# A change to a kernel

A Trainium2 kernel in raw Bass. Each change is traced through the code before it is run; then its result is given, and at the end why.

## The inputs

From the reference program:

~~~python
D_MODEL = 1024
BATCH = 1
SEQ = 256
DEPTH = 4
CTX_LEN = 256
GRID_W = 64
N_MIXERS = 4
QBLOCK = 128
ROPE_THETA = 10000.0
NORM_EPS = 1e-6
LN_EPS = 1e-5
N_MOD = 6
A_HEADS = 16
A_KV_HEADS = 4
A_HEAD_DIM = 64
B_HEADS = 8
B_HEAD_DIM = 64
C_HEADS = 4
C_KEY_DIM = D_MODEL // 2
C_VAL_DIM = D_MODEL
C_GATE_RANK = 16
C_GATE_NORMALIZER = 16.0
C_CHUNK = 64
D_HEADS = 16
D_HEAD_DIM = 64
WIN_R = 8
WIN_C = 16
FF_DIM = 2816
CONV_W = 3
DEEPNORM_ALPHA = (2 * DEPTH) ** 0.25
DEEPNORM_BETA = (8 * DEPTH) ** -0.25
kernel_name = "hybrid_diffusion_interleaved_block"
~~~

The reference program's inputs, by name, type and shape:

~~~text
x: float32 [1, 256, 1024]
c: float32 [1, 1024]
ctx: float32 [1, 256, 1024]
c_ctx: float32 [1024]
mod_w: float32 [4, 1024, 6144]
mod_b: float32 [4, 6144]
ln1_g: float32 [4, 1024]
ln1_b: float32 [4, 1024]
ffn_w_up: float32 [4, 1024, 5632]
ffn_conv_w: float32 [4, 3, 5632]
ffn_conv_b: float32 [4, 5632]
ffn_w_down: float32 [4, 2816, 1024]
ln2_g: float32 [4, 1024]
ln2_b: float32 [4, 1024]
a_w_qkv: float32 [1, 1024, 1536]
a_q_norm: float32 [1, 64]
a_k_norm: float32 [1, 64]
a_w_o: float32 [1, 1024, 1024]
b_w_qkv: float32 [1, 1024, 3072]
b_lambda_q1: float32 [1, 64]
b_lambda_k1: float32 [1, 64]
b_lambda_q2: float32 [1, 64]
b_lambda_k2: float32 [1, 64]
b_subln: float32 [1, 128]
b_w_o: float32 [1, 1024, 1024]
c_w_in: float32 [1, 1024, 3104]
c_w_gate_fwd: float32 [1, 16, 512]
c_b_gate_fwd: float32 [1, 512]
c_w_gate_bwd: float32 [1, 16, 512]
c_b_gate_bwd: float32 [1, 512]
c_norm: float32 [1, 256]
c_w_o: float32 [1, 1024, 1024]
d_w_qkv: float32 [1, 1024, 3072]
d_rpb: float32 [1, 16, 15, 31]
d_w_o: float32 [1, 1024, 1024]
~~~

## The kernel

This version passes the check below. Parts that the changes do not touch are left out, as marked.

~~~python
import math
from contextlib import ExitStack
import numpy as np
import concourse.bass as bass
import concourse.mybir as mybir
f32, f32r = mybir.dt.float32, mybir.dt.float32r
ACT, ALU = mybir.ActivationFunctionType, mybir.AluOpType
AX = mybir.AxisListType.X
P = 128
D, DEPTH = 1024, 4
CTX, LAT = 256, 256
T = CTX + LAT
DT = D // P
FF = 2816
FT = FF // P
GRID_W = 64
N_MOD = 6
A_HEADS, A_KV, B_HEADS, C_HEADS, D_HEADS, HD = 16, 4, 8, 4, 16, 64
C_KEY, C_VAL, C_RANK, C_NORMALIZER = 512, 1024, 16, 16.0
# ... lines 20 to 22 left out
SCALE = HD ** -0.5
LAM_INIT = 0.8 - 0.6 * math.exp(-0.3 * 1)
R_MODB, R_LN1G, R_LN1B, R_LN2G, R_LN2B, R_CB, R_CW = 0, 48, 56, 64, 72, 80, 124
R_LAYER = 256
K_ID, K_SWAP, K_ONES, K_HEAD, K_COS, K_SIN, K_EPS = 0, 128, 256, 384, 512, 768, 1024
K_N = 1032
SLOTS = 4
AHEAD = SLOTS - 1
# ... lines 31 to 33 left out
CH = 128
LEVELS = 7
REL, REL_AHEAD = 4, 2
# ... lines 37 to 39 left out
C_HV = C_VAL // C_HEADS
# ... lines 41 to 68 left out
    def up(self, ins, by=1):
# ... lines 70 to 78 left out
def make_plan(layers):
    slabs, owner, start = [], [], {}
# ... lines 81 to 85 left out
    for i in range(layers):
        start["qkv", i] = (len(slabs), len(owner))
        if i == 0:
            for ft in range(10):
                slabs.append(("f", "a_w_qkv", ft * P, 0, 8))
                owner.append("dve")
                slabs.extend(("mod", 0, 4 + m // 4, m % 4) for m in mods_after("qkv", ft))
            slabs.extend(("v", "a_w_qkv", 1280, q) for q in range(2))
            owner += ["dve"] * 2
        elif i == 1 or i == 3:
            name = "b_w_qkv" if i == 1 else "d_w_qkv"
            for ft in range(16):
                slabs.append(("f", name, ft * P, 0, 8))
                owner.append("act")
            for g in range(4):
# ... lines 101 to 115 stand in the diff
            owner.append("act")
            if i == 0:
                slabs.extend(("mod", 0, 4 + m // 4, m % 4) for m in mods_after("wo", dt))
        mods = [("mod", i + 1, m // 4, m % 4) for m in range(48)] if i + 1 < layers else []
        start["premod", i] = (len(slabs), len(owner))
        slabs.extend(mods[:PREMOD])
        start["up", i] = (len(slabs), len(owner))
        for j in range(FT):
            slabs.extend(("up", i, col) for col in (j * P, FF + j * P))
            owner += ["dve"] * 2
            slabs.extend(mods[PREMOD + 2 * j:PREMOD + 2 * j + 2])
        start["postmod", i] = (len(slabs), len(owner))
        slabs.extend(mods[PREMOD + 2 * FT:])
        start["down", i] = (len(slabs), len(owner))
        for dt in range(DT):
            for k0, nk in ((0, 8), (8, 8), (16, 6)):
                slabs.append(("down", i, dt * P, k0, nk))
            owner.append("act")
    freed, seen = [], {"act": 0, "dve": 0}
# ... lines 135 to 138 left out
def build_program(nc, a, layers=DEPTH, probe=None):
    slabs, freed, start = make_plan(layers)
    n_slabs = len(slabs)
    ctx = ExitStack()
    with ctx:
# ... lines 144 to 150 left out
        h_hi, h_lo = place("h_hi", [P, DT, T], f32r), place("h_lo", [P, DT, T], f32r)
# ... lines 152 to 189 left out
        qk = place("qk", [P, 16, T], at=at)
        v_tok = place("v_tok", [P, 4, D], at=at)
# ... lines 192 to 208 left out
        right = [place(f"right{s}", [P, LEVELS, 2 * CH], at=at) for s in range(2)]
        left = [place(f"left{s}", [P, LEVELS, 2 * CH], at=at) for s in range(2)]
# ... lines 211 to 213 left out
        cum = [place(f"cum{s}", [P, T], at=at) for s in range(2)]
        rel = [place(f"rel{s}", [P, 2 * CH], at=at) for s in range(REL)]
        q_dec = [place(f"q_dec{s}", [P, 2 * CH], at=at) for s in range(2)]
        start_dec = [place(f"start_dec{s}", [P, 2 * CH], at=at) for s in range(2)]
        k_endT, scores = place("k_endT", [P, CH], at=at), place("scores", [P, CH], at=at)
        state = [place(f"state{s}", [P, C_HV], at=at) for s in range(2)]
        zT = place("zT", [64, T], at=at)
        z_raw = place("z_raw", [P, DT, 64], at=z_at)
        z_hi, z_lo = place("z_hi", [P, DT, 64], f32r, at=z_at), place("z_lo", [P, DT, 64], f32r, at=z_at)
# ... lines 223 to 228 left out
        bank = [nc.alloc_psum_tensor(f"bank{b}", [P, NB], f32) for b in range(8)]
# ... lines 230 to 233 left out
        s_hi, s_lo, s_used = sem("slab_hi_ready"), sem("slab_lo_ready"), sem("slab_used")
        s_free = {"act": sem("group_freed_act"), "dve": sem("group_freed_dve")}
# ... lines 236 to 252 left out
        att = {}
        for i in (0, 1, 3):
            att[i] = {n: sem(f"{n}_{i}") for n in (
                "qk_ready", "swapped", "score_full", "biased", "context_copied", "negmax", "exped", "p_ready", "p_turned",
                "pt_ready", "pv_full", "o_hi", "o_lo")}
            if i < 2:
                att[i].update({n: sem(f"{n}_{i}") for n in ("squared_h", "ss_full", "rs_ready", "o_normed")})
        att[2] = {n: sem(f"gla_{n}") for n in (
# ... lines 261 to 309 left out
        def item_of(w):
            return w // 4, w // 2 % 2, slice(CTX * (w % 2), CTX * (w % 2) + 2 * CH)
        def chunk_of(c):
            hd, bwd, cols_w = item_of(c // 2)
            p = c % 2 ^ bwd
            return hd, bwd, p, slice(CH * p, CH * p + CH), slice(cols_w.start + CH * p, cols_w.start + CH * p + CH)
        def states(c):
            return 3 * (c // 4) + min(c % 4 + 1, 3)
        def half(ap, l, right_half):
            v = ap.rearrange("p (n h s) -> p n h s", h=2, s=64 >> l)
            return v[:, :, 1 if right_half else 0, :]
        @block.sync
        def _(sp):
# ... lines 323 to 325 left out
            def load(n):
# ... lines 327 to 330 left out
                dst = raw[n % SLOTS][:, 0:width(slabs[n])].rearrange("p (k c) -> p k c", k=nk)
                sp.dma_start(dst, source).then_inc(loaded[n % SLOTS], 16)
# ... lines 333 to 358 left out
        def _(act):
# ... lines 360 to 364 left out
            def split(n, it=0, per=0):
                if n >= n_slabs:
                    return
                slot = n % SLOTS
                act.wait_ge(loaded[slot], 16 * (n // SLOTS + 1) + 16 * (per // SLOTS) * it)
                if n >= SLOTS:
                    act.wait_ge(s_used, n - SLOTS + 1 + per * it)
                w = SLAB if per else width(slabs[n])
                nc.scalar.activation(whi[slot][:, 0:w], raw[slot][:, 0:w], ACT.Copy).then_inc(s_hi, 1)
            def make_h(st, c):
                cf = coef[st % 2]
                for k in range(DT):
# ... lines 377 to 386 left out
                    nc.scalar.activation(h_hi[:, k, c], res_t[k % 2][:, c], ACT.Copy).then_inc(s_hhi, 1)
            def residual(st, n, fg, per, c):
# ... lines 389 to 396 left out
                for dt in range(DT):
# ... lines 398 to 402 left out
                    act.wait_ge(s_used, n)
                    if dt == 0:
                        act.wait_ge(s_mod_in, mod_events(i, 1))
                    for s, cc in segs(c):
                        ins = nc.scalar.activation(
                            res_t[dt % 2][:, cc], bank[(fg + dt) % 4][:, cc], ACT.Identity,
                            bias=coef[st % 2][:, 5, dt:dt + 1],
                            scale=modT[i % 2][:, mod(st, 2) + dt, s:s + 1])
                    ins.then_inc(s_free["act"], 1)
# ... lines 412 to 421 left out
                nc.scalar.activation(rstd[:, c], rstd[:, c], ACT.Exp, scale=-0.5).then_inc(s_rstd, 1)
# ... lines 423 to 426 left out
            def qkv_norm_rope(n, fg):
                S = att[0]
                def roots(ft):
                    act.wait_ge(S["ss_full"], ft + 1)
                    if ft >= 2:
                        act.wait_ge(s_free["dve"], ft - 1)
                    root(rsa[ft % 2][:], bank[4][:], 1.0 / HD).then_inc(S["rs_ready"], 1)
                for ft in range(10):
                    split(n + AHEAD)
                    n += 1
                    act.wait_ge(s_used, n)
# ... lines 438 to 456 left out
            def qkv_plain(i, n, fg):
                S = att[i]
                for ft in range(16):
                    split(n + ft + AHEAD)
                    act.wait_ge(s_used, n + ft + 1)
                    dst, ps = qk[:, ft, :], bank[(fg + ft) % 4]
                    if i == 3 and ft < 8:
                        dst, source = mirrored(dst[:, CTX:T]), ps[:, CTX:T].rearrange("p (r c) -> p r c", c=GRID_W)
                    else:
                        source = ps[:]
                    nc.scalar.activation(dst, source, ACT.Identity,
                                         scale=SCALE if ft < 8 else 1.0).then_inc(s_free["act"], 1)
                for q in range(8):
                    split(n + 16 + q + AHEAD)
            def attention(i):
# ... lines 472 to 481 left out
                for u in range(len(U) + 6):
                    if u < len(U):
# ... lines 484 to 489 left out
                        for m in range(maps):
                            act.wait_ge(S["negmax"], maps * u + m + 1)
                            b = bank[(2 * u + m) % 4] if maps == 2 else bank[u % 4]
                            dst = (p1, p2)[m][u % 3]
# ... lines 494 to 509 left out
                    if w >= 0 and w % per_o == per_o - 1:
# ... lines 511 to 513 left out
                        if i == 1:
# ... lines 515 to 518 left out
                            nc.scalar.activation(h_hi[:, o, :], o32[:], ACT.Copy).then_inc(S["o_hi"], 1)
                        elif i == 0:
                            nc.scalar.activation(h_hi[:, o, :], bank[6 + o % 2][:], ACT.Copy).then_inc(S["o_hi"], 1)
# ... lines 522 to 524 left out
            def gate(S, u):
                b = 16 + C_HEADS * (u % 2) + u // 2
                act.wait_ge(S["gate_full"], u + 1)
                if u:
                    act.wait_ge(S["cum"], u)
                step.up(nc.scalar.activation(soft[:], bank[7][:], ACT.Abs, bias=small[:, b:b + 1]))
                act.wait_ge(s_act, step.n)
                step.up(nc.scalar.activation(soft[:], soft[:], ACT.Exp, scale=-1.0))
                act.wait_ge(s_act, step.n)
                nc.scalar.activation(soft[:], soft[:], ACT.Ln, bias=one).then_inc(S["gate_soft"], 1)
            def gla_tables():
                S = att[2]
                act.wait_ge(S["zeroed"], 1)
                act.dma_start(z_raw[:, :, 0:C_RANK], a["c_w_in"][0, :, 3072:3088].rearrange("(k p) c -> p k c", p=P)
                              ).then_inc(S["tables_in"], 16)
                act.dma_start(z_raw[:, :, 32:32 + C_RANK], a["c_w_in"][0, :, 3088:3104].rearrange("(k p) c -> p k c", p=P)
                              ).then_inc(S["tables_in"], 16)
# ... lines 542 to 586 stand in the diff
                        if c:
                            act.wait_ge(S["update_full"], states(c) - 1)
                        nc.scalar.activation(k_endT[:], bank[6][:, 0:CH], ACT.Copy).then_inc(S["k_endT"], 1)
                def head_squares(hd):
                    act.wait_ge(S["o_full"], 8 * hd + 8)
                    if hd:
                        act.wait_ge(S["o_lo"], 2 * hd)
                    nc.scalar.activation(o_head[0][:], bank[4][:], ACT.Copy).then_inc(S["o_copied_act"], 1)
                    act.wait_ge(S["o_copied_act"], hd + 1)
                    nc.scalar.activation(sq_head[0][:], o_head[0][:], ACT.Square)
                    act.wait_ge(S["o_copied_dve"], hd + 1)
                    nc.scalar.activation(sq_head[1][:], o_head[1][:], ACT.Square).then_inc(S["squared"], 1)
                def head_root(hd):
                    act.wait_ge(S["ss_full"], hd + 1)
                    root(rstd[:], bank[6][:], 1.0 / C_HV).then_inc(S["rs_ready"], 1)
                def head_hi(hd):
# ... lines 603 to 610 stand in the diff
                    key_end(2 * w)
                    if w + 1 < C_ITEMS:
                        decays(w + 1, 4, 8)
                    if w % 4 == 0 and w:
                        head_root(w // 4 - 1)
                    key_end(2 * w + 1)
                    if w + 2 < C_ITEMS:
                        decays(w + 2, 0, 4)
# ... lines 619 to 624 left out
            for n in range(AHEAD):
                split(n)
            act.wait_ge(s_lam_d, 1)
            nc.scalar.activation(small[:, 11:13], bank[5][:, 0:2], ACT.Exp).then_inc(s_lam_e, 1)
            act.wait_ge(s_cond_t, 1)
            nc.scalar.activation(cond[:].rearrange("p s k -> p (s k)"), bank[4][:, 0:16], ACT.Silu).then_inc(s_cond_a, 1)
# ... lines 631 to 636 left out
            for i in range(layers):
# ... lines 638 to 666 left out
                def two_tiles(it, first=False):
                    for u in range(2):
                        for k in range(2):
                            at_slab = n + per // 2 * u + k
                            split(at_slab + AHEAD, it, per)
                            act.wait_ge(s_used, at_slab + 1 + per * it)
                            tile = FT * k + u + 2 * it
                            nc.scalar.activation(
                                conv[k][u][:, c], bank[2 * u + k][:, c], ACT.Identity,
                                bias=prm[:, bass.ds(R_LAYER * i + R_CB + tile, 1)],
                                scale=prm[:, bass.ds(R_LAYER * i + R_CW + 2 * FT + tile, 1)]).then_inc(s_tap1, 1)
                            if k == 0:
                                act.wait_ge(s_free["dve"], freed[fg][1] + 2 * u + 4 * it)
                                nc.scalar.activation(conv[0][u][:, c], conv[0][u][:, c], ACT.Silu).then_inc(s_silu, 1)
# ... lines 681 to 692 left out
            for k in range(DT):
                act.wait_ge(s_xn, DT * 2 * layers + k + 1)
                g, b = gain(2 * layers)
                nc.scalar.activation(out_f[:, k, :], xn[:, k, CTX:T], ACT.Identity, bias=b[:, k:k + 1],
                                     scale=g[:, k:k + 1]).then_inc(s_outf, 1)
        @block.vector
        def _(dve):
# ... lines 700 to 703 left out
            def split(n, it=0, per=0):
                if n >= n_slabs:
                    return
                slot = n % SLOTS
                dve.wait_ge(s_hi, n + 1 + per * it)
                w = SLAB if per else width(slabs[n])
                nc.vector.tensor_tensor(wlo[slot][:, 0:w], raw[slot][:, 0:w], whi[slot][:, 0:w].bitcast(f32),
                                        ALU.subtract).then_inc(s_lo, 1)
            def mod_row_copy(group, n):
                dve.wait_ge(s_used, n + 1)
# ... lines 714 to 737 left out
            def scale_xn(st, k, c):
# ... lines 739 to 741 left out
                nc.vector.tensor_tensor(xn[:, k, c], xn[:, k, c], rstd[:, c], ALU.mult).then_inc(s_xn, 1)
# ... lines 743 to 751 left out
            def residual(st, n, fg, per, c):
# ... lines 753 to 757 left out
                for dt in range(DT):
# ... lines 759 to 761 left out
                    dve.wait_ge(s_free["act"], freed[fg + dt][1])
                    nc.vector.scalar_tensor_tensor(xn[:, dt, c], xn[:, dt, c], coef[st % 2][:, 4, dt:dt + 1],
                                                   res_t[dt % 2][:, c], ALU.mult, ALU.add).then_inc(s_y, 1)
                    if dt >= 2:
                        add_square(dt - 1)
                    for m in mods_after("wo", dt) if st == 0 else ():
                        split(n + AHEAD)
# ... lines 769 to 774 left out
                if st % 2 == 0 and st // 2 + 1 < layers:
                    for q in range(PREMOD):
                        split(n + q + AHEAD)
                dve.wait_ge(s_stats, st + 1)
                nc.vector.tensor_scalar(mean[:, c], LN_SUM[:, c], 1.0 / D, None, ALU.mult).then_inc(s_mean, 1)
                dve.wait_ge(s_mean, st + 1)
                link(nc.vector.scalar_tensor_tensor(acc_s[:, c], mean[:, c], -1.0, mean[:, c], ALU.mult, ALU.mult))
                link(nc.vector.scalar_tensor_tensor(acc_q[:, c], LN_SQ[:, c], 1.0 / D, acc_s[:, c], ALU.mult, ALU.add))
                nc.vector.tensor_scalar(acc_q[:, c], acc_q[:, c], 0.0, LN_EPS, ALU.max, ALU.add).then_inc(s_var, 1)
            def v_out(n, fg, groups):
# ... lines 785 to 795 stand in the diff
                    dve.wait_ge(S["qk_ready"], ft)
                nc.vector.tensor_tensor(tmp[:], ps, sin, ALU.mult)
                link(nc.vector.tensor_tensor(qk[:, ft, CTX:T], qk[:, ft, CTX:T], cos, ALU.mult))
                nc.vector.tensor_tensor(qk[:, ft, CTX:T], qk[:, ft, CTX:T], tmp[:], ALU.add).then_inc(S["qk_ready"], 1)
            def qkv_norm_rope(n, fg):
                S = att[0]
                def norm(ft):
                    dve.wait_ge(S["rs_ready"], ft + 1)
                    nc.vector.scalar_tensor_tensor(qk[:, ft, :], bank[(fg + ft) % 4][:],
                                                   small[:, 14:15] if ft < 8 else small[:, 1:2],
                                                   rsa[ft % 2][:], ALU.mult, ALU.mult).then_inc(s_free["dve"], 1)
                for ft in range(10):
                    split(n + AHEAD)
# ... lines 809 to 832 left out
            def attention(i):
# ... lines 834 to 836 left out
                def add_bias(u):
                    if u < len(U):
                        hd, s, q0 = U[u]
                        dve.wait_ge(S["score_full"], u + 1)
# ... lines 841 to 847 left out
                for u in range(len(U) + 6):
                    if u < len(U):
# ... lines 850 to 857 left out
                        else:
                            for m in range(maps):
                                dve.wait_ge(S["score_full"], maps * u + m + 1)
# ... lines 861 to 864 left out
                    if 0 <= w < len(U):
# ... lines 866 to 871 left out
                        if maps == 1:
                            nc.vector.tensor_scalar(p1[w % 3][:, 0:nk], p1[w % 3][:, 0:nk], r1, None,
                                                    ALU.mult).then_inc(S["p_ready"], 1)
                        else:
# ... lines 876 to 878 left out
                            nc.vector.scalar_tensor_tensor(p1[w % 3][:, 0:nk], p2[w % 3][:, 0:nk],
                                                           stat[:, 5, w:w + 1], p1[w % 3][:, 0:nk],
                                                           ALU.mult, ALU.add).then_inc(S["p_ready"], 1)
                    w = u - 5
                    if w >= 0 and w % per_o == per_o - 1:
                        o = w // per_o
                        c = slice(CTX, T) if i == 3 else slice(0, T)
                        if i == 1:
# ... lines 887 to 889 left out
                            nc.vector.scalar_tensor_tensor(o32[:], bank[6 + o % 2][:], small[:, 15:16], rsb[:],
                                                           ALU.mult, ALU.mult).then_inc(S["o_normed"], 1)
# ... lines 892 to 897 left out
            def gate(S, u):
                b = 16 + C_HEADS * (u % 2) + u // 2
                dve.wait_ge(S["gate_soft"], u + 1)
                if u:
                    dve.wait_ge(S["cum"], u)
                nc.vector.tensor_scalar(gate_min[:], bank[7][:], small[:, b:b + 1], 0.0, ALU.add,
                                        ALU.min).then_inc(S["gate_min"], 1)
            def gate_sums(S, u):
                bwd = u % 2
                if u >= 2:
                    dve.wait_ge(S["decay"], 16 * (u - 1))
                dve.wait_ge(S["gate_min"], u + 1)
                link(nc.vector.tensor_tensor(gate_min[:], gate_min[:], soft[:], ALU.subtract))
                for c in range(4):
                    v = slice(CH * c, CH * c + CH)
                    src_c, dst_c = gate_min[:, v], cum[u % 2][:, v]
                    if bwd:
# ... lines 915 to 955 stand in the diff
                        dve.wait_ge(S["scores"], c - 1)
                    for h, v in enumerate((slice(0, 4), slice(4, PLANES))):
                        ps = bank[2 * (c % 2) + h][:].rearrange("p (l i) -> p l i", l=4)
                        ins = nc.vector.tensor_tensor(masked[c % 2][:, v, :], ps[:, 0:v.stop - v.start, :],
                                                      same_block[:, v, :], ALU.mult)
                    ins.then_inc(S["masked"], 1)
                    dve.wait_ge(S["masked"], c + 1)
                    if c:
                        dve.wait_ge(S["o_full"], c)
                    nc.vector.tensor_reduce(scores[:], masked[c % 2][:].rearrange("p l i -> p i l"), AX,
                                            ALU.add).then_inc(S["scores"], 1)
                def next_state(c):
                    if c % 4 == 3:
                        return
                    hd, bwd, p, ci, cs = chunk_of(c)
                    dve.wait_ge(S["update_full"], states(c))
                    if c % 4 == 0:
                        nc.vector.tensor_copy(state[0][:], bank[7][:, 0:C_HV]).then_inc(S["state"], 1)
                    else:
                        dve.wait_ge(S["state"], states(c) - 1)
                        end = ci.start if bwd else ci.stop - 1
                        nc.vector.scalar_tensor_tensor(state[c % 4 % 2][:], state[(c % 4 - 1) % 2][:],
                                                       start_dec[c // 2 % 2][:, end:end + 1], bank[7][:, 0:C_HV],
                                                       ALU.mult, ALU.add).then_inc(S["state"], 1)
                def head_copy(hd):
                    dve.wait_ge(S["o_full"], 8 * hd + 8)
# ... lines 982 to 984 left out
                def head_gated(hd):
                    dve.wait_ge(S["rs_ready"], hd + 1)
                    for v in range(2):
                        nc.vector.scalar_tensor_tensor(o_head[v][:], o_head[v][:], small[:, 3 + v:4 + v], rstd[:],
                                                       ALU.mult, ALU.mult).then_inc(S["o_normed"], 1)
                    for v in range(2):
                        dve.wait_ge(S["o_normed"], 2 * hd + v + 1)
                        nc.vector.tensor_tensor(o_head[v][:], o_head[v][:], qk[:, 8 + 2 * hd + v, :],
                                                ALU.mult).then_inc(S["o_gated"], 1)
                def head_lo(hd):
                    for v in range(2):
# ... lines 996 to 1005 stand in the diff
                        gate(S, gates_at(w))
                    if w + 1 < C_ITEMS:
                        build(w + 1, 4, 8)
                    if gates_at(w):
                        gate_sums(S, gates_at(w))
                    next_state(2 * w)
                    add_levels(2 * w + 1)
                    if w + 2 < C_ITEMS:
                        build(w + 2, 0, 4)
# ... lines 1015 to 1028 left out
            nc.vector.tensor_tensor(small[0:HD, 10:11], small[0:HD, 7:8], small[0:HD, 8:9], ALU.mult).then_inc(s_lam_p, 1)
# ... lines 1030 to 1053 left out
            for i in range(layers):
# ... lines 1055 to 1077 left out
                def two_tiles(it, first=False):
                    for u in range(2):
                        for k in range(2):
                            at_slab = n + per // 2 * u + k
                            split(at_slab + AHEAD, it, per)
                            if per == 8 and u == 1 and k == 0:
                                dve.wait_ge(s_used, n + 4 + per * it)
# ... lines 1085 to 1091 left out
                            dst = conv[k][u][:, c].rearrange(runs, t=LAT)
                            nc.vector.scalar_tensor_tensor(dst[:, :, 1:LAT], ps[:, :, 0:LAT - 1], prm[:, bass.ds(w, 1)],
                                                           dst[:, :, 1:LAT], ALU.mult, ALU.add).then_inc(s_tap2, 1)
                            dve.wait_ge(s_tap2, 2 * FT * i + group + 1 + 4 * it)
                            nc.vector.scalar_tensor_tensor(dst[:, :, 0:LAT - 1], ps[:, :, 1:LAT],
                                                           prm[:, bass.ds(4 * FT + w, 1)],
                                                           dst[:, :, 0:LAT - 1], ALU.mult, ALU.add).then_inc(s_free["dve"], 1)
# ... lines 1099 to 1121 left out
        def _(pool):
# ... lines 1123 to 1131 left out
                for k in range(DT):
                    nc.gpsimd.tensor_tensor(xn[:, k, c], xn[:, k, c], mean[:, c], ALU.subtract).then_inc(s_cen, 1)
            def gla():
                S = att[2]
                nc.gpsimd.memset(z_raw[:], 0.0).then_inc(S["zeroed"], 1)
                for s in range(2):
                    nc.gpsimd.memset(right[s][:], 0.0)
# ... lines 1139 to 1145 stand in the diff
                    if j >= REL:
                        pool.wait_ge(S["k_dec"], j - REL + 1)
                        pool.wait_ge(S["q_dec"], j - REL + 1)
                    if w % 2 == 0 and l == 0:
                        pool.wait_ge(S["cum"], w // 2 + 1)
                    s = 64 >> min(l, 6)
                    n2 = 2 * s if l < LEVELS else CH
                    ref = (s if bwd else s - 1) if l < LEVELS else (0 if bwd else CH - 1)
                    v = cum[w // 2 % 2][:, cw].rearrange("p (n s) -> p n s", s=n2)
                    nc.gpsimd.tensor_tensor(rel[j % REL][:].rearrange("p (n s) -> p n s", s=n2), v,
                                            v[:, :, ref:ref + 1].broadcast_to([P, 2 * CH // n2, n2]),
                                            ALU.subtract).then_inc(S["rel"], 1)
                for l in range(REL_AHEAD):
                    relative(0, l)
                for w in range(C_ITEMS):
                    hd, bwd, cw = item_of(w)
                    for l in range(8):
# ... lines 1163 to 1165 left out
                        pool.wait_ge(S["decay"], j + 1)
                        if l < LEVELS:
                            if l == 0 and w >= 2:
                                pool.wait_ge(S["score_full"], 2 * w - 2)
                            dst = (right if bwd else left)[w % 2][:, l, :]
                            nc.gpsimd.tensor_tensor(half(dst, l, bwd), half(qk[:, 4 + hd, cw], l, bwd),
                                                    half(rel[j % REL][:], l, bwd), ALU.mult).then_inc(S["k_dec"], 1)
                        else:
                            if w >= 2:
                                pool.wait_ge(S["turned"], states(2 * w - 3))
                            nc.gpsimd.tensor_tensor(k_end[w % 2][:], qk[:, 4 + hd, cw], rel[j % REL][:],
                                                    ALU.mult).then_inc(S["k_dec"], 1)
            for i in range(layers):
# ... lines 1179 to 1188 left out
                with pool.Fori(0, FT // 2) as it:
                    for u in range(2):
                        pool.wait_ge(s_silu, FT * i + u + 1 + 2 * it)
                        pool.wait_ge(s_free["dve"], freed[fg][1] + 2 * u + 1 + 4 * it)
                        nc.gpsimd.tensor_tensor(g32[u][:, c], conv[0][u][:, c], conv[1][u][:, c],
                                                ALU.mult).then_inc(s_gmul, 1)
                residual(2 * i + 1, c)
        @block.tensor
        def _(pe):
            mm = nc.tensor.matmul
            def three(out, w_hi, w_lo, x_hi, x_lo, first, last, moving_w=False):
                for n, (w, x) in enumerate(((w_hi, x_hi), (w_hi, x_lo), (w_lo, x_hi))):
                    l, r = (x, w) if moving_w else (w, x)
                    ins = mm(out, l, r, start=first and n == 0, stop=last and n == 2)
                return ins
# ... lines 1204 to 1206 left out
            def project_pair(n, outs, x_hi, x_lo, c, ready):
                split_ready(n + 1)
                for k in range(DT):
                    pe.wait_ge(ready[0], ready[1] + k + 1)
                    for j in range(2):
# ... lines 1212 to 1214 left out
                        if k == DT - 1:
                            ins.then_inc(s_used, 1)
            def project(n, out, x_hi, x_lo, c, k0=0, nk=8, first=True, last=True, ready=None, it=0, per=0):
                split_ready(n, it, per)
                slot = n % SLOTS
                for k in range(nk):
                    if ready:
                        pe.wait_ge(ready[0], ready[1] + k0 + k + 1)
                    wc = slice(k * P, (k + 1) * P)
                    ins = three(out[:, c], whi[slot][:, wc], wlo[slot][:, wc], x_hi[:, k0 + k, c], x_lo[:, k0 + k, c],
                                first and k == 0, last and k == nk - 1)
                ins.then_inc(s_used, 1)
            def group_free(fg):
                if fg >= 4:
                    who, count = freed[fg - 4]
                    pe.wait_ge(s_free[who], count)
            def mod_slab(n, group, q, it=0, per=0):
# ... lines 1232 to 1239 left out
                ins.then_inc(s_used, 1)
# ... lines 1241 to 1256 left out
            def v_project(n, fg, groups, between=None):
                for g in range(groups):
                    split_ready(n + 1)
                    for tt in range(4):
                        if between and g == 0 and tt == 2:
                            between()
                        if tt % 2 == 0:
                            group_free(fg + tt // 2)
                        out = bank[(fg + tt // 2) % 4][:, 256 * (tt % 2):256 * (tt % 2) + 256]
                        for k in range(DT):
                            slot, wc = (n + k // 4) % SLOTS, slice(256 * (k % 4), 256 * (k % 4) + 256)
                            tc = slice(tt * P, tt * P + P)
                            ins = three(out, whi[slot][:, wc], wlo[slot][:, wc], h_hi[:, k, tc], h_lo[:, k, tc],
                                        k == 0, k == DT - 1, moving_w=True)
                            if tt == 3 and k % 4 == 3:
                                ins.then_inc(s_used, 1)
                    n, fg = n + 2, fg + 2
            def swapped(S, ft, ps):
                mm(ps, swap, qk[:, ft, CTX:T], start=True, stop=True).then_inc(S["swapped"], 1)
            def qkv_norm_rope(n, fg):
# ... lines 1277 to 1282 left out
                def turn(ft):
                    pe.wait_ge(s_free["dve"], freed[fg + ft][1])
# ... lines 1285 to 1318 left out
            def turn(S, ft, fg):
                pe.wait_ge(s_free["act"], freed[fg + ft][1])
# ... lines 1321 to 1323 left out
            def attention(i):
# ... lines 1325 to 1328 left out
                if i == 3:
                    n_last = freed[start["wo", i][1] - 9]
                    pe.wait_ge(s_free["act"], n_last[1])
# ... lines 1332 to 1336 left out
                pe.wait_ge(s_free["dve"], freed[start["wo", i][1] - 1][1])
                def score(u):
# ... lines 1339 to 1346 left out
                    for m in range(maps):
# ... lines 1348 to 1353 left out
                        mm(b[:, 0:nk], qk[r, qt, q0:q0 + P], keys, start=True, stop=True).then_inc(S["score_full"], 1)
                for u in range(-1, len(U) + 6):
# ... lines 1356 to 1374 left out
                    if u >= 4 and u % 2 == 0 and u - 4 < len(U):
# ... lines 1376 to 1383 left out
                        else:
                            r0 = HD * (hd % 2)
                            vh = hd // (A_HEADS // A_KV) if i == 0 else hd
                            out, vc = bank[6 + o % 2][r0:r0 + HD, CTX * s:CTX * s + 256], slice(HD * vh, HD * vh + HD)
                        kts = 2 if s == 0 else 4
                        for kt in range(kts):
                            ins = mm(out, v_tok[:, kt, vc], pt[p % 2][:, kt, :], start=kt == 0, stop=kt == kts - 1)
                        ins.then_inc(S["pv_full"], 1)
            def gate(S, u):
                if u:
                    pe.wait_ge(S["gate_soft"], u)
                    pe.wait_ge(S["gate_min"], u)
                if u >= 2:
                    pe.wait_ge(S["state"], states(4 * u - 7))
                rows_u = slice(32 * (u % 2), 32 * (u % 2) + C_RANK)
                mm(bank[7][:], w_gate[rows_u, CH * (u // 2):CH * (u // 2) + CH], zT[rows_u, :],
# ... lines 1400 to 1423 stand in the diff
                    hd, bwd, p, ci, cs = chunk_of(c)
                    w = c // 2
                    pe.wait_ge(S["q_dec"], 8 * w + LEVELS)
                    pe.wait_ge(S["k_dec"], 8 * w + LEVELS)
                    if c >= 2:
                        pe.wait_ge(S["masked"], c - 1)
                    ks, qs = (right, left) if bwd else (left, right)
                    out = bank[2 * (c % 2)]
                    for l in range(3):
                        n = CH >> l
                        for b in range(0, CH, n):
                            v = slice(ci.start + b, ci.start + b + n)
# ... lines 1436 to 1444 left out
                    ins.then_inc(S["score_full"], 1)
                def turn_keys(c):
                    hd, bwd, p, ci, cs = chunk_of(c)
                    w = c // 2
                    if c % 4 < 3:
                        pe.wait_ge(S["k_dec"], 8 * w + 8)
                        if c:
                            pe.wait_ge(S["k_endT"], states(c) - 1)
                        if c % 8 == 1 and hd:
                            pe.wait_ge(S["rs_ready"], hd)
                        nc.tensor.transpose(bank[6][:, 0:CH], k_end[w % 2][:, ci], ident).then_inc(S["turned"], 1)
                def chunk(c):
                    hd, bwd, p, ci, cs = chunk_of(c)
# ... lines 1458 to 1460 left out
                    pe.wait_ge(S["q_dec"], 8 * w + 8)
# ... lines 1462 to 1464 left out
                    if c % 4:
                        pe.wait_ge(S["state"], states(c - 1))
                    for v in range(2):
# ... lines 1468 to 1470 left out
                        if c % 4:
                            ins = mm(bank[4 + v][:, cs], state[(c % 4 - 1) % 2][:, vc], q_dec[w % 2][:, ci], start=False,
                                     stop=c % 8 == 7, skip_group_check=True)
                    ins.then_inc(S["o_full"], 1)
                    if c % 4 < 3:
                        pe.wait_ge(S["k_endT"], states(c))
                        if c:
                            pe.wait_ge(S["state"], states(c) - 1)
                        g = min(c // 4 + 2 + (c % 4 >= 2), C_UNITS)
                        pe.wait_ge(S["gate_soft"], g)
                        pe.wait_ge(S["gate_min"], g)
                        mm(bank[7][:, 0:C_HV], k_endT[:], vals, start=True, stop=True).then_inc(S["update_full"], 1)
                def squares_sum(hd, c):
                    pe.wait_ge(S["squared"], hd + 1)
                    pe.wait_ge(S["k_endT"], states(c))
                    for v in range(2):
# ... lines 1487 to 1495 stand in the diff
                    turn_keys(c)
                    if c + 1 < n_chunks:
                        levels(c + 1)
                    chunk(c)
                    if c % 8 == 0 and c:
                        squares_sum(c // 8 - 1, c)
                squares_sum(C_HEADS - 1, n_chunks - 1)
# ... lines 1503 to 1526 left out
            for i in range(layers):
# ... lines 1528 to 1557 left out
                def two_tiles(it, first=False):
                    for u in range(2):
                        at_slab = n + per // 2 * u
                        for k in range(2):
                            pe.wait_ge(s_free["dve"], freed[fg][1] - 4 + 2 * u + k + 4 * it)
# ... lines 1563 to 1627 left out
~~~

## The check

Each version is built for the chip and then run in the instruction-level simulator with its race detector on. The run must end, and the outputs must be finite and agree with the reference within bounds. A version can fail by a data race, a semaphore race, a deadlock, NaN or inf, wrong values, a read of memory that it has not written, or a refusal by the build. The simulator fills memory that was never written with NaN and refuses most reads of bytes that still belong to an earlier tile.

## Change 1, to the kernel above

~~~diff
--- before.py
+++ after.py
@@ -101,15 +101,12 @@
                 slabs.extend(("v", name, 2048 + 256 * g, q) for q in range(2))
                 owner += ["dve"] * 2
         else:
-            for ft in range(8):
-                slabs.append(("f", "c_w_in", ft * P, 0, 8))
+            for ft in range(16):
+                slabs.append(("f", "c_w_in", (2048 + ft * P) if ft < 8 else (ft - 8) * P, 0, 8))
                 owner.append("act")
             for g in range(4):
                 slabs.extend(("v", "c_w_in", 1024 + 256 * g, q) for q in range(2))
                 owner += ["dve"] * 2
-            for ft in range(8):
-                slabs.append(("f", "c_w_in", 2048 + ft * P, 0, 8))
-                owner.append("act")
         start["wo", i] = (len(slabs), len(owner))
         for dt in range(DT):
             slabs.append(("f", "abcd"[i] + "_w_o", dt * P, 0, 8))
@@ -542,45 +539,48 @@
                 act.dma_start(w_gate[0:C_RANK, :], a["c_w_gate_fwd"][0]).then_inc(S["tables_in"], 16)
                 act.dma_start(w_gate[32:32 + C_RANK, :], a["c_w_gate_bwd"][0]).then_inc(S["tables_in"], 16)
                 act.dma_start(same_block[:], a["k_blocks"]).then_inc(S["tables_in"], 16)
+            def decays(w, l0, l1):
+                S = att[2]
+                hd, bwd, cw = item_of(w)
+                for l in range(l0, l1):
+                    act.wait_ge(S["rel"], 8 * w + l + 1)
+                    r = rel[(8 * w + l) % REL]
+                    if l < LEVELS:
+                        for is_q in (1, 0):
+                            v = half(r[:], l, is_q ^ bwd)
+                            ins = nc.scalar.activation(v, v, ACT.Exp, scale=(1 if is_q else -1) / C_NORMALIZER)
+                    else:
+                        if w >= 2:
+                            act.wait_ge(S["state"], states(2 * w - 3))
+                        nc.scalar.activation(r[:], r[:], ACT.Exp, scale=-1 / C_NORMALIZER)
+                        ins = nc.scalar.activation(start_dec[w % 2][:], cum[w // 2 % 2][:, cw], ACT.Exp,
+                                                   scale=1 / C_NORMALIZER)
+                    ins.then_inc(S["decay"], 1)
             def qkv_gla(n, fg):
                 S = att[2]
-                for ft in range(8):
+                nc.scalar.preload_act_table_set("silu_and_others")
+                for ft in range(16):
                     split(n + ft + AHEAD)
                     act.wait_ge(s_used, n + ft + 1)
-                    nc.scalar.activation(qk[:, ft, :], bank[(fg + ft) % 4][:], ACT.Identity,
-                                         scale=CH ** -0.5 if ft < 4 else 1.0).then_inc(s_free["act"], 1)
-                    if ft == 3:
+                    if ft < 8:
+                        nc.scalar.activation(qk[:, 8 + ft, :], bank[(fg + ft) % 4][:], ACT.Silu).then_inc(s_free["act"], 1)
+                    else:
+                        nc.scalar.activation(qk[:, ft - 8, :], bank[(fg + ft) % 4][:], ACT.Identity,
+                                             scale=CH ** -0.5 if ft < 12 else 1.0).then_inc(s_free["act"], 1)
+                    if ft == 4:
                         act.wait_ge(S["tables_in"], 80)
                         nc.scalar.activation(z_hi[:], z_raw[:], ACT.Copy).then_inc(S["z_hi"], 1)
-                gate(S, 0)
-                gate(S, 1)
-                nc.scalar.preload_act_table_set("silu_and_others")
-                for q in range(8):
-                    split(n + 8 + q + AHEAD)
-                for ft in range(8):
-                    split(n + 16 + ft + AHEAD)
-                    act.wait_ge(s_used, n + 16 + ft + 1)
-                    nc.scalar.activation(qk[:, 8 + ft, :], bank[(fg + 16 + ft) % 4][:],
-                                         ACT.Silu).then_inc(s_free["act"], 1)
-                nc.scalar.preload_act_table_set("natural_log_exp_and_others")
+                    if ft == 8:
+                        nc.scalar.preload_act_table_set("natural_log_exp_and_others")
+                for g in range(4):
+                    for q in range(2):
+                        split(n + 16 + 2 * g + q + AHEAD)
+                    if g < 2:
+                        gate(S, g)
+                    else:
+                        decays(g - 2, 0, (8, 4)[g - 2])
             def gla():
                 S = att[2]
-                def decays(w, l0, l1):
-                    hd, bwd, cw = item_of(w)
-                    for l in range(l0, l1):
-                        act.wait_ge(S["rel"], 8 * w + l + 1)
-                        r = rel[(8 * w + l) % REL]
-                        if l < LEVELS:
-                            for is_q in (1, 0):
-                                v = half(r[:], l, is_q ^ bwd)
-                                ins = nc.scalar.activation(v, v, ACT.Exp, scale=(1 if is_q else -1) / C_NORMALIZER)
-                        else:
-                            if w >= 2:
-                                act.wait_ge(S["state"], states(2 * w - 3))
-                            nc.scalar.activation(r[:], r[:], ACT.Exp, scale=-1 / C_NORMALIZER)
-                            ins = nc.scalar.activation(start_dec[w % 2][:], cum[w // 2 % 2][:, cw], ACT.Exp,
-                                                       scale=1 / C_NORMALIZER)
-                        ins.then_inc(S["decay"], 1)
                 def key_end(c):
                     if c % 4 < 3:
                         act.wait_ge(S["turned"], states(c))
@@ -603,8 +603,6 @@
                     for v in range(2):
                         act.wait_ge(S["o_gated"], 2 * hd + v + 1)
                         nc.scalar.activation(h_hi[:, 2 * hd + v, :], o_head[v][:], ACT.Copy).then_inc(S["o_hi"], 1)
-                decays(0, 0, 8)
-                decays(1, 0, 4)
                 for w in range(C_ITEMS):
                     if gates_at(w):
                         gate(S, gates_at(w))
@@ -785,11 +783,13 @@
                 for g in range(groups):
                     for q in range(2):
                         split(n + 2 * g + q + AHEAD)
-                    dve.wait_ge(s_used, n + 2 * g + 2)
-                    for half in range(2):
-                        nc.vector.tensor_copy(v_tok[:, 2 * half:2 * half + 2, 256 * g:256 * g + 256],
-                                              bank[(fg + 2 * g + half) % 4][:].rearrange("p (t c) -> p t c", t=2)
-                                              ).then_inc(s_free["dve"], 1)
+                    values(n, fg, g)
+            def values(n, fg, g):
+                dve.wait_ge(s_used, n + 2 * g + 2)
+                for half in range(2):
+                    nc.vector.tensor_copy(v_tok[:, 2 * half:2 * half + 2, 256 * g:256 * g + 256],
+                                          bank[(fg + 2 * g + half) % 4][:].rearrange("p (t c) -> p t c", t=2)
+                                          ).then_inc(s_free["dve"], 1)
             def rope(S, ft, ps, tmp):
                 dve.wait_ge(S["swapped"], ft + 1)
                 if ft:
@@ -915,41 +915,48 @@
                         src_c, dst_c = src_c[:, ::-1], dst_c[:, ::-1]
                     ins = nc.vector.tensor_tensor_scan(dst_c, ones, src_c, 0.0, ALU.mult, ALU.add)
                 ins.then_inc(S["cum"], 1)
+            def query(w, l):
+                S = att[2]
+                hd, bwd, cw = item_of(w)
+                j = 8 * w + l
+                dve.wait_ge(S["decay"], j + 1)
+                if l < LEVELS:
+                    if l == 0 and w >= 2:
+                        dve.wait_ge(S["score_full"], 2 * w - 2)
+                    dst = (left if bwd else right)[w % 2][:, l, :]
+                    nc.vector.tensor_tensor(half(dst, l, not bwd), half(qk[:, hd, cw], l, not bwd),
+                                            half(rel[j % REL][:], l, not bwd), ALU.mult).then_inc(S["q_dec"], 1)
+                else:
+                    if w >= 2:
+                        dve.wait_ge(S["o_full"], 2 * w - 2)
+                    nc.vector.tensor_tensor(q_dec[w % 2][:], qk[:, hd, cw], start_dec[w % 2][:],
+                                            ALU.mult).then_inc(S["q_dec"], 1)
+            def build(w, l0, l1):
+                for l in range(l0, l1):
+                    query(w, l)
             def qkv_gla(n, fg):
                 S = att[2]
-                for ft in range(8):
+                for ft in range(16):
                     split(n + ft + AHEAD)
-                    if ft == 3:
+                    if ft == 5:
                         dve.wait_ge(S["z_hi"], 1)
                         nc.vector.tensor_tensor(z_lo[:], z_raw[:], z_hi[:].bitcast(f32), ALU.subtract).then_inc(S["z_lo"], 1)
                 dve.wait_ge(S["z_full"], 1)
                 nc.vector.tensor_copy(zT[:], bank[4][0:64, :]).then_inc(S["z_copied"], 1)
-                for u in range(2):
-                    gate(S, u)
-                    gate_sums(S, u)
-                v_out(n + 8, fg + 8, 4)
-                for ft in range(8):
-                    split(n + 16 + ft + AHEAD)
+                for g in range(4):
+                    for q in range(2):
+                        split(n + 16 + 2 * g + q + AHEAD)
+                    if g < 2:
+                        gate(S, g)
+                        gate_sums(S, g)
+                    else:
+                        if g == 2:
+                            dve.wait_ge(s_free["act"], freed[fg + 15][1])
+                            dve.wait_ge(S["zeroed"], 2)
+                        build(g - 2, 0, (8, 4)[g - 2])
+                    values(n + 16, fg + 16, g)
             def gla():
                 S = att[2]
-                def query(w, l):
-                    hd, bwd, cw = item_of(w)
-                    j = 8 * w + l
-                    dve.wait_ge(S["decay"], j + 1)
-                    if l < LEVELS:
-                        if l == 0 and w >= 2:
-                            dve.wait_ge(S["score_full"], 2 * w - 2)
-                        dst = (left if bwd else right)[w % 2][:, l, :]
-                        nc.vector.tensor_tensor(half(dst, l, not bwd), half(qk[:, hd, cw], l, not bwd),
-                                                half(rel[j % REL][:], l, not bwd), ALU.mult).then_inc(S["q_dec"], 1)
-                    else:
-                        if w >= 2:
-                            dve.wait_ge(S["o_full"], 2 * w - 2)
-                        nc.vector.tensor_tensor(q_dec[w % 2][:], qk[:, hd, cw], start_dec[w % 2][:],
-                                                ALU.mult).then_inc(S["q_dec"], 1)
-                def build(w, l0, l1):
-                    for l in range(l0, l1):
-                        query(w, l)
                 def add_levels(c):
                     dve.wait_ge(S["score_full"], c + 1)
                     if c >= 2:
@@ -996,10 +1003,6 @@
                         dve.wait_ge(S["o_hi"], 2 * hd + v + 1)
                         nc.vector.tensor_tensor(h_lo[:, 2 * hd + v, :], o_head[v][:],
                                                 h_hi[:, 2 * hd + v, :].bitcast(f32), ALU.subtract).then_inc(S["o_lo"], 1)
-                dve.wait_ge(s_free["act"], freed[start["qkv", 2][1] + 7][1])
-                dve.wait_ge(S["zeroed"], 2)
-                build(0, 0, 8)
-                build(1, 0, 4)
                 for w in range(C_ITEMS):
                     add_levels(2 * w)
                     if gates_at(w):
@@ -1139,7 +1142,7 @@
                     ins = nc.gpsimd.memset(left[s][:], 0.0)
                 ins.then_inc(S["zeroed"], 1)
                 pool.wait_ge(S["zeroed"], 2)
-                pool.wait_ge(s_free["act"], freed[start["qkv", 2][1] + 7][1])
+                pool.wait_ge(s_free["act"], freed[start["qkv", 2][1] + 15][1])
                 def relative(w, l):
                     hd, bwd, cw = item_of(w)
                     j = 8 * w + l
@@ -1400,24 +1403,21 @@
                    start=True, stop=True).then_inc(S["gate_full"], 1)
             def qkv_gla(n, fg):
                 S = att[2]
-                for ft in range(8):
+                for ft in range(16):
                     group_free(fg + ft)
                     if ft == 1:
                         project_pair(n, (bank[fg % 4], bank[(fg + 1) % 4]), h_hi, h_lo, slice(0, T), (s_hlo, 4 * DT))
                     elif ft:
                         project(n + ft, bank[(fg + ft) % 4], h_hi, h_lo, slice(0, T))
-                pe.wait_ge(S["z_lo"], 1)
-                for k in range(DT):
-                    ins = three(bank[4][0:64, :], z_hi[:, k, :], z_lo[:, k, :], h_hi[:, k, :], h_lo[:, k, :],
-                                k == 0, k == DT - 1)
-                ins.then_inc(S["z_full"], 1)
+                    if ft == 11:
+                        pe.wait_ge(S["z_lo"], 1)
+                        for k in range(DT):
+                            ins = three(bank[4][0:64, :], z_hi[:, k, :], z_lo[:, k, :], h_hi[:, k, :], h_lo[:, k, :],
+                                        k == 0, k == DT - 1)
+                        ins.then_inc(S["z_full"], 1)
                 pe.wait_ge(S["z_copied"], 1)
                 gate(S, 0)
-                gate(S, 1)
-                v_project(n + 8, fg + 8, 4)
-                for ft in range(8):
-                    group_free(fg + 16 + ft)
-                    project(n + 16 + ft, bank[(fg + 16 + ft) % 4], h_hi, h_lo, slice(0, T))
+                v_project(n + 16, fg + 16, 4, between=lambda: gate(S, 1))
             def gla():
                 S = att[2]
                 def levels(c):
@@ -1487,9 +1487,9 @@
                         ins = mm(bank[6][:], ones, sq_head[v][:], start=v == 0, stop=v == 1)
                     ins.then_inc(S["ss_full"], 1)
                 n_chunks = 2 * C_ITEMS
-                pe.wait_ge(s_free["act"], freed[start["wo", 2][1] - 1][1])
-                pe.wait_ge(s_free["dve"], freed[start["wo", 2][1] - 9][1])
+                pe.wait_ge(s_free["act"], freed[start["wo", 2][1] - 9][1])
                 levels(0)
+                pe.wait_ge(s_free["dve"], freed[start["wo", 2][1] - 1][1])
                 for c in range(n_chunks):
                     if c % 2 == 0 and gates_at(c // 2):
                         gate(S, gates_at(c // 2))
~~~

### Trace

1. The hunks in order.
   - Plan for layer 2: slabs become 16 "f" (gate columns 2048.. first, then q and k columns 0..), then 8 "v". Owners become 16 act, then 8 dve.
   - ACT: `decays` is hoisted. `qkv_gla` runs 16 projections (Silu into qk[8..15], Identity into qk[0..7]), takes `z_hi` at ft 4, then for each g does two splits and either `gate` or `decays`. `gla` loses its opening decays.
   - DVE: `values` is factored out. `query` and `build` are hoisted. `qkv_gla` does z_lo at ft 5, then two splits, gate plus sums or build, then `values`. `gla` loses two waits and two builds.
   - Pool: the s_free["act"] wait moves from group 7 to group 15.
   - PE: 16 projections with z (bank 4) after ft 11, gate 0, and `v_project` with gate 1 as `between`. `gla` waits for act group 15, runs `levels(0)`, then waits for the last dve group.

2. Column bookkeeping. ft 0..7 loads 2048+128·ft and lands in qk[8+ft]. ft 8..11 loads columns 0..511 (q) into qk[0..3] with `CH ** -0.5`. ft 12..15 loads 512..1023 (k) into qk[4..7] with scale 1. `query` reads qk[hd] and Pool reads qk[4 + hd], so the layout is unchanged. The v slabs sit at n+16..n+23, matching `v_project(n + 16, fg + 16, 4, ...)` and `values(n + 16, fg + 16, g)`. The totals are still 24 slabs and 24 groups.

3. Does z keep its chain? ACT at ft 4 has passed s_used ≥ n+5 and tables_in ≥ 80, then increments z_hi. DVE at ft 5 has done split(n+8), then waits for z_hi and increments z_lo. PE waits z_lo ≥ 1 after ft 11. ACT's split(n+8) needs s_used ≥ n+5, which PE supplied at ft 4. No cycle exists here. The aliasing behind `z_at` is in omitted lines.

4. ACT tables. Silu runs for ft 0..7 after `silu_and_others`; Copy and Identity are filler functions in every set, by the Trainium skill's page "ScalarE: Activation LUTs". The exp/ln set is preloaded at ft 8, before any gate or decay. The table order is sound.

5. The projection phase by counts. A split of slab N on ACT waits `act.wait_ge(s_used, n - SLOTS + 1 + per * it)`, which is s_used ≥ N−3. At ft 0, split(n+3) needs n. At ft 8, split(n+11) needs n+8. At ft 15, split(n+18) needs n+15, supplied by PE's projection 14. PE's projection 15 needs slab n+15, split at ft 12. After projection 15, s_used is n+16. All of this drains.

6. DVE in that phase runs ahead through split(n+18), then waits z_full, which PE gives after ft 11. It copies bank 4 to zT and increments z_copied. PE waits z_copied, then issues gate 0 into bank 7. For u = 0 `gate` has no wait on PE, so gate_full reaches 1.

7. ACT now enters g = 0. q = 0 is split(n+19), needing s_used ≥ n+16, which is present. q = 1 is split(n+16+1+3) = split(n+20), needing s_used ≥ n+17. Only then does `gate(S, 0)` run and produce gate_soft = 1. The question is whether PE can supply n+17 by itself.

8. PE enters `v_project` with g = 0. split_ready(n+17) is satisfied, since those slabs were split at ft 13 and 14. tt = 0 and tt = 1 run after group_free(fg+16), which needs act group fg+12. At tt = 2, `if between and g == 0 and tt == 2: between()` calls gate(S, 1), whose first lines are `pe.wait_ge(S["gate_soft"], u)` and `pe.wait_ge(S["gate_min"], u)` with u = 1. The increment of s_used for slab n+16 is under `if tt == 3 and k % 4 == 3`, which comes after this call. So s_used stays at n+16 while PE waits.

9. Could another instruction raise s_used or gate_soft? s_used is raised only by PE's projections, mod slabs and `v_project`, all in PE program order; layer 2's qkv has no mod slabs. gate_soft is raised by the last Ln of ACT's gate, which sits behind split(n+20). The loop closes: ACT waits s_used ≥ n+17, PE must first pass gate_soft ≥ 1, and ACT must first pass split(n+20).

10. DVE is caught too. Its split(n+20) waits `s_hi, n + 1`, meaning n+21, which ACT never issues; gate_min therefore stays 0. The old code ran both gates on ACT and DVE before any v-phase split beyond n+18, and PE ran both gates before `v_project`. That order is what the diff removed. No timing alters these counts.

11. Remaining places, briefly. `build(0, 0, 8)` waits act group fg+15 and zeroed ≥ 2, and the Pool waits group 15 too, so q and k are complete before their reads.

12. `levels(0)` on PE writes banks 0 and 1 before the s_free["dve"] wait. Group counts are 12+8+44+8 = 72 for layer 0 and 24+8+44+8 = 84 for layer 1, so fg = 156 and fg % 4 = 0. Banks 0 and 1 last hold v groups fg+20 and fg+21, read by `values` at g = 2. That read follows `build(0, 0, 8)` in DVE order, while levels(0) needs q_dec ≥ 7 and k_dec ≥ 7, not that copy. PE's g = 3 waits only for groups fg+18 and fg+19. Nothing printed orders the bank 0/1 writes after those reads. This is a second fault, a possible bank conflict, reached only after the v phase.

13. Weighing: the cycle of steps 7 to 10 is certain on every schedule and comes in g = 0 of the v phase. The race of step 12 lies beyond it and would not be reached. The forecast is a hang in layer 2's qkv, with ACT at split(n+20), PE at gate 1 and DVE at its split(n+20).

Verdict before the run: it deadlocks (chance of passing: 3 in 100).

### Result

The version deadlocked.

~~~text
DeadlockException: Deadlock detected!
simulate(): machine quiescent with 26 timeline(s) still parked — deadlock:
  core 0 I-16160: parked on SemWait { wait: SyncWait { sync_type: semaphore, id: 210, ant_name: Some("gla_gate_soft"), wait_mode: sem_ge_imm, wait_value: Some(1), wait_reg: None }, receive_overhead_ns: 12 }
  core 0 I-3490: parked on SemWait { wait: SyncWait { sync_type: semaphore, id: 106, ant_name: Some("slab_used"), wait_mode: sem_ge_imm, wait_value: Some(349), wait_reg: None }, receive_overhead_ns: 8 }
  core 0 I-7568: parked on SemWait { wait: SyncWait { sync_type: semaphore, id: 104, ant_name: Some("slab_hi_ready"), wait_mode: sem_ge_imm, wait_value: Some(353), wait_reg: None }, receive_overhead_ns: 7 }
[cut]
~~~

## Trying a fix

Steps 7 to 10 found it: `slab_used` 349 is ACT's split(n+20), `slab_hi_ready` 353 DVE's, `gla_gate_soft` 1 PE's gate 1; the message is cut. ACT and DVE must finish gate 0 before split(n+20). Step 12's unguarded `levels(0)` also needs a wait for v group 21.

~~~diff
--- before.py
+++ after.py
@@ -574,9 +574,9 @@
                         nc.scalar.preload_act_table_set("natural_log_exp_and_others")
                 for g in range(4):
+                    if g < 2:
+                        gate(S, g)
                     for q in range(2):
                         split(n + 16 + 2 * g + q + AHEAD)
-                    if g < 2:
-                        gate(S, g)
-                    else:
+                    if g >= 2:
                         decays(g - 2, 0, (8, 4)[g - 2])
             def gla():
@@ -945,10 +945,10 @@
                 nc.vector.tensor_copy(zT[:], bank[4][0:64, :]).then_inc(S["z_copied"], 1)
                 for g in range(4):
-                    for q in range(2):
-                        split(n + 16 + 2 * g + q + AHEAD)
                     if g < 2:
                         gate(S, g)
                         gate_sums(S, g)
-                    else:
+                    for q in range(2):
+                        split(n + 16 + 2 * g + q + AHEAD)
+                    if g >= 2:
                         if g == 2:
                             dve.wait_ge(s_free["act"], freed[fg + 15][1])
@@ -1489,4 +1489,5 @@
                 n_chunks = 2 * C_ITEMS
                 pe.wait_ge(s_free["act"], freed[start["wo", 2][1] - 9][1])
+                pe.wait_ge(s_free["dve"], freed[start["wo", 2][1] - 3][1])
                 levels(0)
                 pe.wait_ge(s_free["dve"], freed[start["wo", 2][1] - 1][1])
~~~

Gate 0 now needs only `z_copied`, so PE passes gate 1 and raises `s_used` to n+17 for split(n+20). Gate 1 on ACT needs `gate_full` 2 and `cum` 1, both available; later splits then drain. The new PE wait needs only `values` at g = 2, which needs no later PE work, so it closes no cycle. The remaining risk is memory: `z_at` and the aliases of `qk` rest on left-out lines. Chance of passing: 84 in 100.

The patched version passed the check.

The run confirms that the three hunks together pass the check; the version was not run on a chip. They cure the cycle. No run tested the wait before `levels(0)` alone, so the second fault is not proven. "ACT and DVE must finish gate 0" is too strong: PE could issue gate 1 after g = 0 instead. The patch gives up splitting slabs n+19 and n+20 before gate 0.

## Why change 1 failed

The deciding rule comes from the code: a wait blocks everything after it on that engine, and only PE raises `s_used`. Before the change, ACT ran `gate(S, 0)` and `gate(S, 1)` before the v-phase splits, and PE ran both gates before `v_project`. A chip would hang too (not run), since the waits are real semaphore waits whose counts no timing changes.

The trace in hindsight. The forecast was right. Steps 7 to 9 decided it, and step 10 added DVE. With n = 332 they hold by count. The n+18 that step 10 gives for the old code is the new plan's count: in the old plan both gates came right after split(n+10). The result settles that `split_ready`, whose body is left out, did not stop PE before gate 1. Step 3 left the `z_at` aliasing open; the patched version passes with it.

Step 12's second fault was never shown by a run. It recounts: 72 + 84 = 156, so groups fg+20 and fg+21 are banks 0 and 1, read by `values` after `build(0, 0, 8)`. The body of `levels` is partly left out, though DVE's `masked` product reads both banks. The patched version orders this: its added `s_free["dve"]` wait counts group fg+21 before `levels(0)`, and the wait for the last group stays behind it.

To carry over. When a wait is moved in front of an increment on one engine, check that the other engines can produce what it waits for without first waiting for that increment or a later one of that engine. List each engine's waits in program order with the counts reached so far.
